# A change to a kernel

A Trainium2 kernel in Tile. Each change is traced through the code before it is run; then its result is given, and at the end why.

## The inputs

From the reference program:

~~~python
D_MODEL = 2048
BATCH = 1
SEQ = 256
DEPTH = 2
DEC_BATCH = 1
DEC_SEQ = 64
PAST_LEN = 512
CHUNK = 64
N_EVEN = (DEPTH + 1) // 2
N_ODD = DEPTH // 2
MLA_HEADS = 8
Q_RANK = 512
KV_RANK = 512
NOPE_DIM = 128
ROPE_DIM = 64
V_DIM = 128
ROPE_THETA = 10000.0
MLA_SCALE = (NOPE_DIM + ROPE_DIM) ** -0.5
MLA_QBLK = 128
MASK_NEG = -1e30
POOL_WINDOWS = (2, 4, 8, 16)
POOL_GROUPS = len(POOL_WINDOWS)
POOL_WIDTH = D_MODEL - MLA_HEADS * V_DIM
POOL_GROUP_DIM = POOL_WIDTH // POOL_GROUPS
POOL_KEEP = max(POOL_WINDOWS) - 1
IN_EVEN = Q_RANK + KV_RANK + ROPE_DIM + POOL_WIDTH
C_HEADS = 16
HEAD_F = 128
HEAD_I = D_MODEL // C_HEADS
C_FDIM = C_HEADS * HEAD_F
C_IDIM = C_HEADS * HEAD_I
IN_ODD = 2 * C_FDIM + 2 * C_IDIM
HGRN_BLK = 32
F_MIN = 1e-30
D_FF = 5632
CONV_W = 3
EPS = 1e-6
kernel_name = "mla_pool_hgrn2_convffn_stream_step"
F32 = jnp.float32
~~~

The reference program's inputs, by name, type and shape:

~~~text
x_prompt: float32 [1, 256, 2048]
x_sample: float32 [1, 64, 2048]
cache_mla_latent: float32 [1, 1, 512, 512]
cache_mla_krope: float32 [1, 1, 512, 64]
state_pool: float32 [1, 1, 15, 1024]
state_hgrn: float32 [1, 1, 16, 128, 128]
state_ffn_conv: float32 [2, 1, 2, 11264]
g_mix: float32 [2, 2048]
g_ffn: float32 [2, 2048]
g_final: float32 [2048]
w_in_a: float32 [1, 2048, 2112]
g_qa: float32 [1, 512]
w_qb: float32 [1, 512, 1536]
g_kva: float32 [1, 512]
w_uk: float32 [1, 512, 8, 128]
w_uv: float32 [1, 512, 8, 128]
w_pool: float32 [1, 4, 256, 256]
pool_scale: float32 [1, 1024]
w_out_a: float32 [1, 2048, 2048]
w_in_c: float32 [1, 2048, 8192]
lb_param: float32 [1, 2048]
g_onorm: float32 [1, 128]
w_out_c: float32 [1, 2048, 2048]
w_up: float32 [2, 2048, 11264]
conv_w: float32 [2, 3, 11264]
conv_b: float32 [2, 11264]
w_down: float32 [2, 5632, 2048]
~~~

## The kernel

This version passes the check below. Parts that the changes do not touch are left out, as marked.

~~~python
import numpy as np
import concourse.bacc as bacc
import concourse.bass as bass
import concourse.tile as tile
from concourse import mybir
from concourse.bass_utils import run_bass_kernel_spmd
F32 = mybir.dt.float32
F32R = mybir.dt.float32r
U8 = mybir.dt.uint8
AF = mybir.ActivationFunctionType
ALU = mybir.AluOpType
AX = mybir.AxisListType
P = 128
D = 2048
KD = D // P
LP, LS = 256, 64
T = LP + LS
PAST = 512
NKEY = T + PAST
DFF = 5632
MFF = DFF // P
QF = 11
NQ = MFF // QF
HEADS = 8
RD = 64
SCALE = (128 + RD) ** -0.5
CHEADS = 16
EPS = 1e-6
F_MIN = 1e-30
WINDOWS = (2, 4, 8, 16)
KEEP = 15
SUB = 8
CH = 8
RAW = 4
AHEAD = 3
NTILES = 6160
V_MIX, V_FFN, V_FIN, V_QA, V_KVA, V_PS, V_LB, V_ON, V_CNT, NV = 0, 32, 64, 80, 84, 88, 96, 112, 113, 129
LEVELS = (1, 2, 4, 8, 16, 32, 64)
class Trunk:
    def __init__(self, nc, tc, io):
        self.nc, self.tc, self.io = nc, tc, io
        self.order = []
        self.uid = 0
        self.pending = []
        self.bgs = []
        self.next_hi = self.next_lo = 0
    def name(self, s="t"):
        self.uid += 1
        return f"{s}{self.uid}"
    def psum(self):
        return self.ps.tile([P, 512], F32, tag="ps", name=self.name("ps"))
    def quad(self, dt=F32):
        return self.qp.tile([P, 4, T], dt, tag="q", name=self.name("q"))
    def tmp(self, tag, shape, dt=F32, bufs=2, pool=None):
        return (pool or self.tp).tile(shape, dt, tag=tag, bufs=bufs, name=self.name(tag))
    def load_chunk(self, c):
        if c * CH >= NTILES:
            return
        t = self.wp.tile([P, CH, P], F32, tag="raw", bufs=RAW, name=self.name("raw"))
        self.nc.sync.dma_start(t, self.io["w"][c].rearrange("p (t m) -> p t m", t=CH))
        self.raw[c] = t
    def split_hi(self, s):
        per = CH // SUB
        c, o = s // per, (s % per) * SUB
        hi = self.wp.tile([P, SUB, P], F32R, tag="whi", bufs=AHEAD + 1, name=self.name("whi"))
        self.nc.scalar.copy(hi, self.raw[c][:, o:o + SUB])
        self.whl[s] = [hi, None]
    def split_lo(self, s):
        per = CH // SUB
        c, o = s // per, (s % per) * SUB
        lo = self.wp.tile([P, SUB, P], F32R, tag="wlo", bufs=AHEAD + 1, name=self.name("wlo"))
        self.nc.vector.tensor_tensor(lo, self.raw[c][:, o:o + SUB], self.whl[s][0].bitcast(F32), op=ALU.subtract)
        self.whl[s][1] = lo
        if o + SUB == CH:
            del self.raw[c]
            self.load_chunk(c + RAW)
    def start_stream(self):
        self.raw, self.whl = {}, {}
        for c in range(RAW):
            self.load_chunk(c)
    def split_ahead(self, hi, lo):
        last = NTILES // SUB - 1
        while self.next_hi <= min(hi, last):
            self.split_hi(self.next_hi)
            self.next_hi += 1
        while self.next_lo <= min(lo, last):
            self.split_lo(self.next_lo)
            self.next_lo += 1
    def next_w(self, key, k, m):
        n = len(self.order)
        self.order.append((key, k, m))
        s, i = divmod(n, SUB)
        if i == 0:
            self.whl.pop(s - 1, None)
            self.split_ahead(s + AHEAD, s + AHEAD - 1)
        if i == 5:
            self.split_ahead(-1, s + AHEAD)
        hi, lo = self.whl[s]
        return hi[:, i], lo[:, i]
    def later(self, tiles, fn):
        self.pending.append([tiles, fn])
    def flush(self):
        while self.pending:
            todo, self.pending = self.pending, []
            for _, fn in todo:
                fn()
    def tick(self):
        for e in self.pending:
            e[0] -= 1
        due = [e for e in self.pending if e[0] <= 0]
        if due:
            self.pending = [e for e in self.pending if e[0] > 0]
            for e in due:
                e[1]()
        for e in list(self.bgs):
            e[1] -= 1
            if e[1] <= 0:
                self.step_bg(e)
    def add_bg(self, gen, delay):
        self.bgs.append([gen, delay])
    def step_bg(self, e):
        try:
            e[1] = next(e[0])
        except StopIteration:
            self.bgs.remove(e)
    def drain_bg(self):
        while self.bgs:
            self.step_bg(self.bgs[0])
    def mm(self, acc, key, k, m, xs, first, last):
        wh, wl = self.next_w(key, k, m)
        xh, xl = xs
        t = self.nc.tensor
        t.matmul(acc, wh, xh, start=first, stop=False)
        t.matmul(acc, wh, xl, start=False, stop=False)
        t.matmul(acc, wl, xh, start=False, stop=last)
        self.tick()
    def gemm(self, key, ms, ks, xs, evac, first=1, rest=1, tail=0, on_k=None, before=None):
        groups = [ms[:first]]
        i = first
        while i < len(ms):
            groups.append(ms[i:i + rest])
            i += rest
        for gi, g in enumerate(groups):
            accs = [self.psum()[:, :T] for _ in g]
            if gi == 0 and tail:
                steps = [(j, k) for j in range(len(g)) for k in ks[:-tail]]
                steps += [(j, k) for j in range(len(g)) for k in ks[-tail:]]
            else:
                steps = [(j, k) for k in ks for j in range(len(g))]
            for j, k in steps:
                if gi == 0 and on_k is not None and j == 0:
                    on_k(k)
                self.mm(accs[j], key, k, g[j], xs(k), k == ks[0], k == ks[-1])
            if gi == 0 and before is not None:
                before()
            for j, m in enumerate(g):
                evac(m, accs[j])
    def split_scaled(self, hi, lo, src, g, wait=0):
        self.nc.scalar.activation(hi, src, AF.Copy, scale=g)
        self.soon(wait, lambda: self.nc.vector.scalar_tensor_tensor(
            lo, src, g, hi.bitcast(F32), op0=ALU.mult, op1=ALU.subtract))
    def split_plain(self, hi, lo, src, wait=0):
        self.nc.scalar.copy(hi, src)
        self.soon(wait, lambda: self.nc.vector.tensor_tensor(lo, src, hi.bitcast(F32), op=ALU.subtract))
    def soon(self, wait, fn):
        if wait:
            self.later(wait, fn)
        else:
            fn()
    def new_ssq(self):
        return self.cp.tile([P, T], F32, tag="ssq", bufs=2, name=self.name("ssq"))
    def add_sq(self, ssq, src, first, wait=0):
        nc = self.nc
        if first:
            nc.scalar.activation(ssq, src, AF.Square)
        else:
            sq = self.cp.tile([P, T], F32, tag="sq", bufs=2, name=self.name("sq"))
            nc.scalar.activation(sq, src, AF.Square)
            self.soon(wait, lambda: nc.vector.tensor_add(ssq, ssq, sq))
    def std(self, ssq, n):
        p = self.psum()[:, :T]
        self.nc.tensor.matmul(p, self.ones, ssq, start=True, stop=True)
        std = self.cp.tile([P, T], F32, tag="std", bufs=1, name=self.name("std"))
        self.nc.scalar.activation(std, p, AF.Sqrt, bias=self.eps, scale=1.0 / n)
        return std
    def rstd(self, std, tag="rstd", bufs=2):
        r = self.cp.tile([P, T], F32, tag=tag, bufs=bufs, name=self.name(tag))
        self.nc.vector.reciprocal(r, std)
        return r
    def vec(self, i):
        return self.vecs[:, i:i + 1]
    def xt(self, k):
        return self.x[k // 4][:, k % 4]
    def begin_norm(self, gbase):
        self.xh = [self.quad(F32R) for _ in range(4)]
        self.xl = [self.quad(F32R) for _ in range(4)]
        self.ssq = self.new_ssq()
        self.gbase = gbase
    def prep(self, k, wait=2):
        src = self.xt(k)
        self.split_scaled(self.xh[k // 4][:, k % 4], self.xl[k // 4][:, k % 4], src, self.vec(self.gbase + k), wait)
        self.add_sq(self.ssq, src, k == 0, wait)
    def end_norm(self):
        std = self.std(self.ssq, D)
        def end():
            self.r = self.rstd(std)
        self.later(3, end)
    def spread(self, held, evac, start=4, step=4):
        self.later(start, self.end_norm)
        for i, (m, acc) in enumerate(held):
            self.later(start + 7 + step * i, lambda m=m, acc=acc: evac(m, acc))
    def xs(self, k):
        return self.xh[k // 4][:, k % 4], self.xl[k // 4][:, k % 4]
    def add_x(self, m, acc):
        self.nc.vector.tensor_add(self.xt(m), acc, self.xt(m))
    def run(self):
        nc, tc, io = self.nc, self.tc, self.io
        with (
            tc.tile_pool(name="cp", bufs=1) as self.cp,
            tc.tile_pool(name="wp", bufs=1) as self.wp,
            tc.tile_pool(name="qp", bufs=20) as self.qp,
            tc.tile_pool(name="ps", bufs=8, space=bass.MemoryType.PSUM) as self.ps,
        ):
            cp = self.cp
            self.vecs = cp.tile([P, NV], F32, name="vecs")
# ... lines 226 to 231 left out
            self.mats = cp.tile([P, 3, P], F32, name="mats")
            nc.gpsimd.dma_start(self.mats, io["mats"])
            self.ones, self.ident, self.perm = (self.mats[:, i] for i in range(3))
            self.eps = cp.tile([P, 1], F32, name="eps")
# ... lines 236 to 242 left out
    def layer0(self):
        nc, tc, io = self.nc, self.tc, self.io
        with tc.tile_pool(name="l0", bufs=1) as self.tp:
            tp = self.tp
            self.latT = tp.tile([P, 4, NKEY], F32, name="latT")
            self.kpe = tp.tile([P, NKEY], F32, name="kpe")
            self.latn = tp.tile([P, 7, 512], F32, name="latn")
            self.rope = tp.tile([P, 2, T], F32, name="rope")
# ... lines 251 to 256 left out
            with tc.tile_pool(name="l0a", bufs=1) as self.sp:
                ys = self.project()
                self.flush()
            with tc.tile_pool(name="l0b", bufs=1) as self.sp:
                self.attention(ys)
    def project(self):
        nc, io = self.nc, self.io
        poolst = self.sp.tile([P, 8, KEEP], F32, name="poolst")
        poolout = self.sp.tile([P, 8, 2, KEEP], F32, name="poolout")
# ... lines 266 to 271 left out
        def on_k(k):
            if k + 3 < KD:
                self.prep(k + 3)
        ckv = self.quad()
        st = {}
        def evac_kv(m, acc):
            if m == 0:
                st["ssq"] = self.new_ssq()
            nc.vector.tensor_tensor(ckv[:, m], acc, self.r, op=ALU.mult)
            self.add_sq(st["ssq"], ckv[:, m], m == 0, 2)
        pre = []
# ... lines 283 to 285 left out
        def evac_rope(m, acc):
            kr = self.tmp("kr", [P, T], bufs=1)
            nc.vector.tensor_tensor(kr, acc, self.r, op=ALU.mult)
            self.later(4, lambda: self.rotate(kr, [(self.kpe[:, :T], slice(0, P))]))
            self.later(8, lambda: nc.gpsimd.dma_start(io["o_kpe"], self.kpe[:RD, :T]))
        self.gemm("rope", [0], list(range(KD)), self.xs, evac_rope)
        def lat_std():
            st["std"] = self.std(st["ssq"], 512)
        def lat_norm():
            rkv = self.rstd(st["std"], tag="rkv", bufs=1)
            for m in range(4):
                nc.vector.scalar_tensor_tensor(
                    self.latT[:, m, :T], ckv[:, m], self.vec(V_KVA + m), rkv, op0=ALU.mult, op1=ALU.mult)
            nc.gpsimd.dma_start(io["o_lat"], self.latT[:, :, :T])
        def lat_tr(i, n):
            p = self.psum()
            for m in range(4):
                nc.tensor.transpose(p[:, m * P:(m + 1) * P], self.latT[:, m, i * P:(i + 1) * P], self.ident)
            nc.scalar.copy(self.latn[:n, i], p[:n])
# ... lines 305 to 309 left out
        sq = {}
        def evac_q(m, acc):
            if m == 0:
                sq["ssq"] = self.new_ssq()
                sq["h"], sq["l"] = self.quad(F32R), self.quad(F32R)
            nc.vector.tensor_tensor(cq[:, m], acc, self.r, op=ALU.mult)
            self.add_sq(sq["ssq"], cq[:, m], m == 0, 2)
            self.split_scaled(sq["h"][:, m], sq["l"][:, m], cq[:, m], self.vec(V_QA + m), 2)
        self.gemm("q", list(range(4)), list(range(KD)), self.xs, evac_q)
        def q_std():
            sq["std"] = self.std(sq["ssq"], 512)
        def q_norm():
            self.rq = self.rstd(sq["std"], tag="rq", bufs=1)
# ... lines 323 to 327 left out
        NE = KEEP + LP + KEEP + LS
# ... lines 329 to 356 left out
        def evac_p(m, acc):
            self.split_scaled(yh[m // 4][:, m % 4], yl[m // 4][:, m % 4], acc, self.vec(V_PS + m))
# ... lines 359 to 362 left out
        def ys(k):
            k -= 8
            return yh[k // 4][:, k % 4], yl[k // 4][:, k % 4]
# ... lines 366 to 374 left out
        for dst, rows in outs:
# ... lines 376 to 380 left out
    def attention(self, yp):
        nc, tc, io = self.nc, self.tc, self.io
        def pool_half(a, b, **kw):
            self.gemm("wo_a", list(range(a, b)), list(range(8, 16)), yp, self.add_x, **kw)
        pool_half(0, 6, first=2, tail=2)
# ... lines 386 to 393 left out
        tiles = [(u, i, min(P, n - i * P)) for u, n in ((4, 576), (0, 64), (1, 128), (2, 192), (3, 256))
                 for i in range(-(-n // P))]
        qn = self.qn
        def part_a(j):
            s = {}
            qt = self.quad(F32R).rearrange("p (a h) t -> p a h t", a=2)
            def evac_n(m, acc):
                q = self.tmp("qn", [P, T], pool=self.sp)
                nc.vector.tensor_tensor(q, acc, self.rq, op=ALU.mult)
                self.split_plain(qt[:, 0, m % 2], qt[:, 1, m % 2], q)
            def evac_r(m, acc):
                kr = self.tmp("kr", [P, T], bufs=1)
                nc.vector.tensor_tensor(kr, acc, self.rq, op=ALU.mult)
                b = bd[j % 2]
                self.later(5, lambda: self.rotate(
                    kr, [(b[0:64, :, 0:64], slice(0, 64)), (b[64:128, :, 64:128], slice(64, 128))]))
# ... lines 410 to 414 left out
            for hh in range(2):
                h = 2 * j + hh
                def evac_l(m, acc, hh=hh):
                    dst = ql[m // 2][:, m % 2, :, hh]
                    src = acc.rearrange("p (c q) -> p c q", q=64)
                    if m % 2:
                        nc.scalar.copy(dst, src)
                    else:
                        nc.vector.tensor_copy(dst, src)
# ... lines 424 to 429 left out
            def norm(u, v, o, n):
                if u == 4:
                    nc.vector.tensor_add(v[:, 4:5], v[:, 4:5], v[:, 5:6])
                nc.vector.reciprocal(v[:, 6:7], v[:, 4:5])
                nc.vector.tensor_scalar_mul(pq[:, o:o + n], pq[:, o:o + n], v[:, 6:7])
# ... lines 435 to 458 left out
        def part_d(j, pq):
            pt = self.tmp("pt", [P, len(tiles), P], bufs=1, pool=self.sp)
            for b in range(0, len(tiles), 4):
                g = tiles[b:b + 4]
                p = self.psum()
                for i, (u, kt, n) in enumerate(g):
                    o = off[u] + kt * P
                    nc.tensor.transpose(p[:, i * P:(i + 1) * P], pq[:, o:o + P], self.ident)
                nc.vector.tensor_copy(pt[:, b:b + len(g)], p[:, :len(g) * P].rearrange("p (i q) -> p i q", q=P))
            return pt
        def part_e(j, pt):
            oh = [self.quad(F32R) for _ in range(2)]
            ol = [self.quad(F32R) for _ in range(2)]
            finish = lambda: None
            for u in units:
                mine = [(i, kt, n) for i, (uu, kt, n) in enumerate(tiles) if uu == u]
                p = self.psum()
                for r in range(4):
                    for x, (i, kt, n) in enumerate(mine):
                        rows, lt = slice(0, n), (2 + kt if u == 4 else kt)
                        nc.tensor.matmul(p[:, r * P:(r + 1) * P], self.latn[rows, lt, r * P:(r + 1) * P],
                                         pt[rows, i], start=x == 0, stop=x == len(mine) - 1)
                pv = p.rearrange("p (r h q) -> p r h q", r=4, h=2)
                parts = [(t[:, :, u * 64:(u + 1) * 64] for t in (oh[hh], ol[hh])) for hh in range(2)]
                parts = [(hh, *x) for hh, x in enumerate(parts)]
                for hh, dh, dl in parts:
                    nc.scalar.copy(dh, pv[:, :, hh])
                finish()
                def finish(parts=parts, pv=pv):
                    for hh, dh, dl in parts:
                        nc.vector.tensor_tensor(dl, pv[:, :, hh], dh.bitcast(F32), op=ALU.subtract)
            finish()
            return oh, ol
        def part_f(j, o):
            for hh in range(2):
                h = 2 * j + hh
                def evac(m, acc, h=h):
                    self.split_plain(yh[h // 4][:, h % 4], yl[h // 4][:, h % 4], acc)
                self.gemm(f"uv{h}", [0], list(range(4)), lambda k, hh=hh: (o[0][hh][:, k], o[1][hh][:, k]), evac)
        ql = part_a(0)
        pool_half(6, 10)
        pq = part_b(0, ql)
        pool_half(10, 12)
        prev = None
        for j in range(4):
            ql = part_a(j + 1) if j < 3 else None
            pt = part_d(j, pq)
            if j == 0:
                pool_half(12, KD)
            if prev is not None:
                part_f(j - 1, prev)
            if j < 3:
                pq = part_b(j + 1, ql)
            prev = part_e(j, pt)
        ys = lambda k: (yh[k // 4][:, k % 4], yl[k // 4][:, k % 4])
        accs = [self.psum()[:, :T] for _ in range(4)]
        for k in range(6):
            for m in range(4):
                self.mm(accs[m], "wo_a", k, m, ys(k), k == 0, False)
        part_f(3, prev)
        self.begin_norm(V_FFN)
        def evac(m, acc):
            self.add_x(m, acc)
            self.prep(m)
        acc4 = self.psum()[:, :T]
        for k in range(6):
            self.mm(acc4, "wo_a", k, 4, ys(k), k == 0, False)
        for m in range(4):
            for k in (6, 7):
                self.mm(accs[m], "wo_a", k, m, ys(k), False, k == 7)
            evac(m, accs[m])
        for k in (6, 7):
            self.mm(acc4, "wo_a", k, 4, ys(k), False, k == 7)
        evac(4, acc4)
        self.gemm("wo_a", list(range(5, KD)), list(range(8)), ys, evac)
        self.flush()
    def ffn(self, l, next_g):
        nc, tc, io = self.nc, self.tc, self.io
        with tc.tile_pool(name=f"ffn{l}", bufs=1) as self.tp:
            cw = self.tp.tile([P, 2 * MFF, 6], F32, name=self.name("cw"))
            nc.gpsimd.dma_start(cw, io["conv"][l])
            cs = self.tp.tile([P, 2 * MFF, 2, 2], F32, name=self.name("cs"))
            NE = 4 + T
            held = {}
            def conv(m, acc):
                hx = self.tmp("hx", [P, NE], bufs=4)
                nc.gpsimd.memset(hx[:, 0:2], 0.0)
                nc.gpsimd.tensor_copy(hx[:, 2 + LP:4 + LP], cw[:, m, 4:6])
                nc.vector.tensor_tensor(hx[:, 2:2 + LP], acc[:, :LP], self.r[:, :LP], op=ALU.mult)
                nc.vector.tensor_tensor(hx[:, 4 + LP:], acc[:, LP:], self.r[:, LP:], op=ALU.mult)
                nc.gpsimd.tensor_copy(cs[:, m, 0], hx[:, LP:LP + 2])
                nc.gpsimd.tensor_copy(cs[:, m, 1], hx[:, NE - 2:])
                c = self.tmp("c", [P, NE - 2], bufs=4)
                nc.scalar.activation(c, hx[:, 2:], AF.Identity, bias=cw[:, m, 3:4], scale=cw[:, m, 2:3])
                return hx, c
            def taps(m, hx, c):
                nc.vector.scalar_tensor_tensor(c, hx[:, 1:NE - 1], cw[:, m, 1:2], c, op0=ALU.mult, op1=ALU.add)
                nc.vector.scalar_tensor_tensor(c, hx[:, :NE - 2], cw[:, m, 0:1], c, op0=ALU.mult, op1=ALU.add)
            def evac_up(m, acc):
                hx, c = conv(m, acc)
                def rest_a():
                    taps(m, hx, c)
                    s = self.tmp("sa", [P, NE - 2])
                    nc.scalar.activation(s, c, AF.Silu)
                    held[m] = s
                def rest_b(uh=uh, ul=ul):
                    taps(m, hx, c)
                    s = held.pop(m - MFF)
                    u = self.tmp("u", [P, T])
                    nc.vector.tensor_tensor(u[:, :LP], s[:, :LP], c[:, :LP], op=ALU.mult)
                    nc.vector.tensor_tensor(u[:, LP:], s[:, LP + 2:], c[:, LP + 2:], op=ALU.mult)
                    i = (m - MFF) % QF
                    self.split_plain(uh[i // 4][:, i % 4], ul[i // 4][:, i % 4], u, 2)
                self.later(2, rest_a if m < MFF else rest_b)
            for q in range(NQ):
                uh = [self.quad(F32R) for _ in range(3)]
                ul = [self.quad(F32R) for _ in range(3)]
                ms = [m for j in range(QF) for m in (q * QF + j, MFF + q * QF + j)]
                if q == 0:
                    pre = []
                    def hold(m, acc):
                        pre.append((m, acc))
                    self.gemm(f"up{l}", ms[:4], list(range(KD)), self.xs, hold, first=4)
                    self.spread(pre, evac_up)
                    self.gemm(f"up{l}", ms[4:], list(range(KD)), self.xs, evac_up)
                else:
                    self.gemm(f"up{l}", ms, list(range(KD)), self.xs, evac_up)
                last = q == NQ - 1
                if last:
                    nc.gpsimd.dma_start(io["o_conv"][l], cs)
                    if next_g is not None:
                        self.begin_norm(next_g)
                    else:
                        self.ssq = self.new_ssq()
                def evac_down(m, acc):
                    self.add_x(m, acc)
                    if last:
                        if next_g is not None:
                            self.prep(m)
                        else:
                            self.add_sq(self.ssq, self.xt(m), m == 0)
                us = lambda k, q=q: (uh[(k - q * QF) // 4][:, (k - q * QF) % 4],
                                     ul[(k - q * QF) // 4][:, (k - q * QF) % 4])
                self.gemm(f"down{l}", list(range(KD)), list(range(q * QF, (q + 1) * QF)), us, evac_down,
                          first=2, tail=1)
            self.flush()
    def layer1(self):
        nc, tc, io = self.nc, self.tc, self.io
        with tc.tile_pool(name="l1", bufs=1) as self.tp:
            tp = self.tp
            self.masks = tp.tile([P, 8, T], U8, name="masks")
            for i in range(8):
                t = self.tmp("ht", [P, T])
                nc.gpsimd.dma_start(t, io["masks"][i])
                nc.gpsimd.tensor_copy(self.masks[:, i], t)
            lbs = tp.tile([P, 4, CHEADS], F32, name="lbs")
            lb, oml = lbs[:, 0], lbs[:, 1]
            e, rs = lbs[:, 2], lbs[:, 3]
            src = self.vecs[:, V_LB:V_LB + CHEADS]
            nc.vector.tensor_sub(e, src, src)
            nc.scalar.activation(e, e, AF.Exp)
            nc.vector.reciprocal(rs, e)
            nc.vector.tensor_mul(rs, e, rs)
            nc.vector.tensor_sub(lb, rs, rs)
            nc.vector.tensor_scalar(lb, lb, 0.0, 1.0, op0=ALU.max, op1=ALU.min)
            nc.vector.tensor_scalar(oml, lb, -1.0, 1.0, op0=ALU.mult, op1=ALU.add)
            self.oh = [self.quad(F32R) for _ in range(4)]
            self.ol = [self.quad(F32R) for _ in range(4)]
            cur = {}
            def evac(i, acc):
                h, kind = divmod(i, 4)
                d = cur[h]
                t = self.tmp("hv" if kind == 1 else "ht", [P, T], bufs=2)
                nc.vector.tensor_tensor(t, acc, self.r, op=ALU.mult)
                if kind == 1:
                    d["v"] = t
                    return
                s = self.tmp("hs", [P, T], bufs=2)
                nc.scalar.activation(s, t, AF.Sigmoid)
                def rest_f():
                    nc.vector.tensor_scalar(t, s, oml[:, h:h + 1], lb[:, h:h + 1], op0=ALU.mult, op1=ALU.add)
                    d["f"] = self.tmp("hf", [P, T], bufs=2)
                    d["k"] = self.tmp("hk", [P, T], bufs=3)
                    nc.vector.tensor_scalar_max(d["f"], t, F_MIN)
                    nc.vector.tensor_scalar(d["k"], t, -1.0, 1.0, op0=ALU.mult, op1=ALU.add)
                def rest_qg():
                    n = "hq" if kind == 2 else "hg"
                    d[n] = self.tmp(n, [P, T], bufs=kind)
                    nc.vector.tensor_tensor(d[n], t, s, op=ALU.mult)
                self.later(4, rest_qg if kind else rest_f)
            ks = list(range(KD))
            for h in range(CHEADS):
                cur[h] = {}
                ms = [4 * h + i for i in range(4)]
                if h == 0:
                    pre = []
                    self.gemm("in_c", ms, ks, self.xs, lambda m, acc: pre.append((m, acc)), first=4)
                    self.spread(pre, evac)
                else:
                    self.gemm("in_c", ms, ks, self.xs, evac)
                self.add_bg(self.hgrn(h, cur[h]), 32 if h == 0 else 10)
            ys = lambda k: (self.oh[k // 4][:, k % 4], self.ol[k // 4][:, k % 4])
            self.gemm("wo_c", list(range(KD)), list(range(8)), ys, self.add_x)
            self.drain_bg()
            self.begin_norm(V_FFN + KD)
            def evac2(m, acc):
                self.add_x(m, acc)
                self.prep(m)
            self.gemm("wo_c", list(range(KD)), list(range(8, 16)), ys, evac2)
            self.flush()
    def hgrn(self, h, d):
        nc, io = self.nc, self.io
        q, k, f, v, g = d["hq"], d["k"], d["f"], d["v"], d["hg"]
        s0 = self.tmp("s0", [P, P], bufs=2)
        nc.gpsimd.dma_start(s0, io["s0"][h])
        WIN = ((0, 0, P), (P, P, P), (LP, LP - LS, LS))
        at = self.tmp("at", [P, T], bufs=2)
        nc.gpsimd.memset(at, 0.0)
        vt = self.tmp("vt", [P, 3, P], bufs=2)
        kt = self.tmp("kt", [P, 3, P], bufs=1)
        def turn(src, dst):
            p = self.psum()
            for i, (_, w, _) in enumerate(WIN):
                nc.tensor.transpose(p[:, i * P:(i + 1) * P], src[:, w:w + P], self.ident)
            nc.scalar.copy(dst, p[:, :3 * P].rearrange("p (i c) -> p i c", c=P))
        def level(kk, qq, n):
            p = self.psum()[:, :T]
            for c, w, m in WIN[:n]:
                nc.tensor.matmul(p[:, c:c + m], kk[:, w:w + P], qq[:, c:c + m], start=True, stop=True)
            return p
        def place(i, p, n):
            e = WIN[n - 1][0] + WIN[n - 1][2]
            nc.vector.copy_predicated(at[:, :e], self.masks[:, i, :e], p[:, :e])
        p = level(k, q, 3)
        q1 = self.tmp("hq1", [P, T], bufs=2)
        nc.vector.tensor_tensor(q1, q, f, op=ALU.mult)
        q = q1
        yield 2
        place(0, p, 3)
        turn(v, vt)
        yield 4
        tot = f
        for i, hb in enumerate(LEVELS):
            n = 2 if hb == 64 else 3
            e = LP if hb == 64 else T
            p = level(k, q, n)
            yield 2
            qv = q[:, :e].rearrange("p (b two h) -> p b two h", two=2, h=hb)
            kv = k[:, :e].rearrange("p (b two h) -> p b two h", two=2, h=hb)
            nb = e // (2 * hb)
            tv = tot[:, :2 * nb].rearrange("p (b two) -> p b two", two=2)
            nc.vector.tensor_tensor(qv[:, :, 1], qv[:, :, 1], tv[:, :, 0:1].to_broadcast([P, nb, hb]), op=ALU.mult)
            nc.vector.tensor_tensor(kv[:, :, 0], kv[:, :, 0], tv[:, :, 1:2].to_broadcast([P, nb, hb]), op=ALU.mult)
            nt = self.tmp(f"tot{hb}", [P, nb], bufs=2 if hb >= 32 else 1)
            nc.vector.tensor_tensor(nt, tv[:, :, 0], tv[:, :, 1], op=ALU.mult)
            place(i + 1, p, n)
            if hb == 32:
                tot_s = nt[:, 4:5]
            tot = nt
            yield 4
        turn(k, kt)
        yield 5
        st = self.psum()
        nc.tensor.matmul(st[:, 0:P], kt[:, 0], vt[:, 0], start=True, stop=True)
        nc.tensor.matmul(st[:, P:2 * P], kt[:, 1], vt[:, 1], start=True, stop=True)
        nc.tensor.matmul(st[:, 2 * P:3 * P], kt[LS:, 2], vt[LS:, 2], start=True, stop=True)
        s1 = self.tmp("s1", [P, P])
        so = self.tmp("so", [P, 2, P])
        nc.scalar.copy(s1, st[:, 0:P])
        yield 2
        nc.vector.scalar_tensor_tensor(so[:, 0], s1, tot[:, 1:2], st[:, P:2 * P], op0=ALU.mult, op1=ALU.add)
        nc.vector.scalar_tensor_tensor(so[:, 1], s0, tot_s, st[:, 2 * P:3 * P], op0=ALU.mult, op1=ALU.add)
        nc.gpsimd.dma_start(io["o_hgrn"][h], so)
        yield 3
        o = self.psum()[:, :T]
        nc.tensor.matmul(o[:, :P], vt[:, 0], at[:, :P], start=True, stop=True)
        nc.tensor.matmul(o[:, P:LP], vt[:, 1], at[:, P:LP], start=True, stop=False)
        nc.tensor.matmul(o[:, P:LP], s1, q[:, P:LP], start=False, stop=True)
        nc.tensor.matmul(o[:, LP:], vt[LS:, 2], at[LS:, LP:], start=True, stop=False)
        nc.tensor.matmul(o[:, LP:], s0, q[:, LP:], start=False, stop=True)
        sq = self.tmp("osq", [P, T], bufs=1)
        ob = self.tmp("ob", [P, T], bufs=1)
        nc.scalar.activation(sq, o, AF.Square)
        yield 2
        nc.vector.tensor_copy(ob, o)
        yield 3
        std = self.std(sq, P)
        yield 5
        r = self.rstd(std, tag="ro", bufs=1)
        nc.vector.tensor_tensor(ob, ob, r, op=ALU.mult)
        nc.vector.scalar_tensor_tensor(ob, ob, self.vec(V_ON), g, op0=ALU.mult, op1=ALU.mult)
        hi, lo = self.oh[h // 4][:, h % 4], self.ol[h // 4][:, h % 4]
        nc.scalar.copy(hi, ob)
        yield 3
        nc.vector.tensor_tensor(lo, ob, hi.bitcast(F32), op=ALU.subtract)
    def final(self):
        nc, io = self.nc, self.io
        r = self.rstd(self.std(self.ssq, D))
        for i in range(4):
            for j in range(4):
                nc.vector.scalar_tensor_tensor(
                    self.x[i][:, j], self.x[i][:, j], self.vec(V_FIN + 4 * i + j), r, op0=ALU.mult, op1=ALU.mult)
            nc.sync.dma_start(io["o_y"][i], self.x[i])
def constants():
    mats = np.zeros((P, 3, P), np.float32)
    mats[:, 0] = 1.0
    mats[:, 1] = np.eye(P, dtype=np.float32)
    for o in range(P):
        mats[o // 64 * 64 + (o % 64 + 32) % 64, 2, o] = 1.0
    inv = (10000.0 ** (-np.arange(0, RD, 2) / RD)).astype(np.float32)
    pos = np.concatenate([np.arange(LP), PAST + np.arange(LS)]).astype(np.float32)
    ang = (pos[:, None] * inv[None, :]).astype(np.float64)
    c, s = np.cos(ang).astype(np.float32).T, np.sin(ang).astype(np.float32).T
    rope = np.stack([np.concatenate([c, c, c, c]), np.concatenate([-s, s, -s, s])], axis=1)
    masks = np.zeros((8, P, T), np.float32)
    a = np.arange(P)
    block = np.zeros((8, P, P), bool)
    block[0] = np.eye(P, dtype=bool)
    for i, hb in enumerate(LEVELS):
        sb, tb = a[:, None] // hb, a[None, :] // hb
        block[i + 1] = (sb % 2 == 0) & (tb == sb + 1)
    for i in range(8):
        masks[i, :, :P] = masks[i, :, P:LP] = block[i]
        if i < 7:
            masks[i, LS:, LP:] = block[i][LS:, LS:]
    return mats, np.ascontiguousarray(rope), masks
def columns(v):
    return np.asarray(v, np.float32).reshape(-1, P).T
def kernel(x_prompt, x_sample, cache_mla_latent, cache_mla_krope, state_pool, state_hgrn, state_ffn_conv,
           g_mix, g_ffn, g_final, w_in_a, g_qa, w_qb, g_kva, w_uk, w_uv, w_pool, pool_scale, w_out_a,
           w_in_c, lb_param, g_onorm, w_out_c, w_up, conv_w, conv_b, w_down):
    A = np.asarray
    mats, rope, masks = constants()
    xT = np.concatenate([A(x_prompt)[0], A(x_sample)[0]]).T
    cl, ck = A(cache_mla_latent)[0, 0], A(cache_mla_krope)[0, 0]
    sp = A(state_pool)[0, 0]
    sc = A(state_ffn_conv)[:, 0]
    cw, cb = A(conv_w), A(conv_b)
    conv = np.concatenate([cw, cb[:, None], sc], axis=1)
    wi = A(w_in_a)[0]
    wq = A(w_qb)[0].reshape(512, HEADS, 128 + RD)
    mat = {
        "q": wi[:, :512], "kv": wi[:, 512:1024], "rope": np.concatenate([wi[:, 1024:1088]] * 2, axis=1),
        "z": wi[:, 1088:],
        "qb": np.concatenate([wq[:, :, :128].reshape(512, -1), wq[:, :, 128:].reshape(512, -1)], axis=1),
        "wo_a": A(w_out_a)[0], "in_c": None, "wo_c": A(w_out_c)[0],
    }
    wc = A(w_in_c)[0].reshape(D, 4, CHEADS, P)
    mat["in_c"] = wc[:, [1, 2, 0, 3]].transpose(0, 2, 1, 3).reshape(D, -1)
    for g in range(4):
        mat[f"pool{g}"] = A(w_pool)[0, g]
    for h in range(HEADS):
        mat[f"uk{h}"] = A(w_uk)[0, :, h].T
        mat[f"uv{h}"] = A(w_uv)[0, :, h]
    for l in range(2):
        mat[f"up{l}"], mat[f"down{l}"] = A(w_up)[l], A(w_down)[l]
    vecs = np.concatenate([
        columns(A(g_mix)), columns(A(g_ffn)), columns(g_final), columns(A(g_qa)[0]), columns(A(g_kva)[0]),
        columns(A(pool_scale)[0]), columns(A(lb_param)[0]), columns(A(g_onorm)[0]),
        np.broadcast_to((1.0 / np.arange(1, 17)).astype(np.float32), (P, 16)),
    ], axis=1)
    latn = np.zeros((640, 512), np.float32)
    latn[LS:LS + PAST] = cl
    ins = {
        "x": xT.reshape(4, 4, P, T).transpose(0, 2, 1, 3),
        "vecs": vecs, "mats": mats, "rope": rope, "masks": masks,
        "poolst": sp.T.reshape(8, P, KEEP).transpose(1, 0, 2),
        "latT": cl.T.reshape(4, P, PAST).transpose(1, 0, 2),
        "kpe": np.concatenate([ck.T, ck.T]),
        "latn": latn.reshape(5, P, 512).transpose(1, 0, 2),
        "conv": conv.reshape(2, 6, 2 * MFF, P).transpose(0, 3, 2, 1),
        "s0": A(state_hgrn)[0, 0],
    }
    outs = {
        "o_y": (4, P, 4, T), "o_lat": (P, 4, T), "o_kpe": (RD, T), "o_pool": (P, 8, 2, KEEP),
        "o_conv": (2, P, 2 * MFF, 2, 2), "o_hgrn": (CHEADS, P, 2, P),
    }
    nc = bacc.Bacc("TRN2", target_bir_lowering=False, num_devices=1)
    ins = {n: np.ascontiguousarray(a) for n, a in ins.items()}
    io = {n: nc.dram_tensor(n, a.shape, mybir.dt.from_np(a.dtype), kind="ExternalInput").ap() for n, a in ins.items()}
    io["w"] = nc.dram_tensor("w", (NTILES // CH, P, CH * P), F32, kind="ExternalInput").ap()
    for n, s in outs.items():
        io[n] = nc.dram_tensor(n, s, F32, kind="ExternalOutput").ap()
    with tile.TileContext(nc) as tc:
        with tc.manual_schedule():
            trunk = Trunk(nc, tc, io)
            trunk.run()
    w = np.empty((NTILES // CH, P, CH, P), np.float32)
    for n, (key, k, m) in enumerate(trunk.order):
        w[n // CH, :, n % CH] = mat[key][k * P:(k + 1) * P, m * P:(m + 1) * P]
    ins["w"] = w.reshape(NTILES // CH, P, CH * P)
    r = run_bass_kernel_spmd(nc, [ins], core_ids=[0]).results[0]
    y = r["o_y"].transpose(0, 2, 1, 3).reshape(D, T).T
    lat = r["o_lat"].transpose(1, 0, 2).reshape(512, T).T
    kpe = r["o_kpe"].T
    pool = r["o_pool"].transpose(2, 3, 1, 0).reshape(2, KEEP, 1024)
    cv = r["o_conv"].transpose(3, 0, 4, 2, 1).reshape(2, 2, 2, 2 * DFF)
    hg = r["o_hgrn"].transpose(2, 0, 1, 3)
    C = np.ascontiguousarray
    return (
        C(y[None, :LP]), C(y[None, LP:]),
        C(lat[None, None, :LP]), C(kpe[None, None, :LP]), C(pool[0][None, None]), C(hg[0][None, None]),
        C(cv[0][:, None]),
        C(lat[None, None, LP:]), C(kpe[None, None, LP:]), C(pool[1][None, None]), C(hg[1][None, None]),
        C(cv[1][:, None]),
    )
~~~

## The check

Each version is built for the chip and then run in the instruction-level simulator with its race detector on. The run must end, and the outputs must be finite and agree with the reference within bounds. A version can fail by a data race, a semaphore race, a deadlock, NaN or inf, wrong values, a read of memory that it has not written, or a refusal by the build. The simulator fills memory that was never written with NaN and refuses most reads of bytes that still belong to an earlier tile. Tile gives a tile its slot at its first write; tiles of one tag take their slots in the order in which the code first writes them, while other ready work may be reordered; a deadlock over slots is found when the kernel is built. The race detector takes semaphore waits and drains, with what follows from them, as order. Queue order serves between TensorE's matmuls and transposes, except in the row-tile case below; on another engine it does not order a compute instruction's write after an earlier compute instruction's read, whatever the distance. It also counts as data races, when nothing orders them, two engines on one PSUM bank and 32-partition quadrant, reads included; two matmuls from different row tiles of one tiling mode into one bank and quadrant; and two Pool instructions in which different Q7 cores both read or both write the same 16 partitions, the cores being counted from each operand's start partition. A wait on an engine's compute instruction covers its earlier compute instructions. Most reads of SBUF or PSUM bytes last written under another tensor's name are refused, padding included.

## Change 1, to the kernel above

~~~diff
--- before.py
+++ after.py
@@ -606,11 +606,12 @@
         nc, tc, io = self.nc, self.tc, self.io
         with tc.tile_pool(name="l1", bufs=1) as self.tp:
             tp = self.tp
-            self.masks = tp.tile([P, 8, T], U8, name="masks")
-            for i in range(8):
-                t = self.tmp("ht", [P, T])
-                nc.gpsimd.dma_start(t, io["masks"][i])
-                nc.gpsimd.tensor_copy(self.masks[:, i], t)
+            self.masks = tp.tile([P, 8, P], U8, name="masks")
+            t = self.tmp("hs", [P, 8, P], bufs=1)
+            nc.gpsimd.dma_start(t, io["masks"])
+            nc.gpsimd.tensor_copy(self.masks, t)
+            self.qz = tp.tile([P, 2, P], F32, name="qz")
+            nc.gpsimd.memset(self.qz, 0.0)
             lbs = tp.tile([P, 4, CHEADS], F32, name="lbs")
             lb, oml = lbs[:, 0], lbs[:, 1]
             e, rs = lbs[:, 2], lbs[:, 3]
@@ -626,37 +627,44 @@
             self.ol = [self.quad(F32R) for _ in range(4)]
             cur = {}
             def evac(i, acc):
-                h, kind = divmod(i, 4)
-                d = cur[h]
-                t = self.tmp("hv" if kind == 1 else "ht", [P, T], bufs=2)
-                nc.vector.tensor_tensor(t, acc, self.r, op=ALU.mult)
-                if kind == 1:
-                    d["v"] = t
+                pr, kind, hh = i // 8, i % 8 // 2, i % 2
+                d = cur[pr]
+                n = ("hf", "hq", "hv", "hg")[kind]
+                if not hh:
+                    d[n] = self.tmp(n, [P, 2 * T], bufs=2 if kind < 2 else 1)
+                t = d[n]
+                if not hh:
+                    nc.vector.tensor_tensor(t[:, :T], acc, self.r, op=ALU.mult)
                     return
-                s = self.tmp("hs", [P, T], bufs=2)
+                nc.vector.tensor_tensor(t[:, T + LS:], acc[:, :LP], self.r[:, :LP], op=ALU.mult)
+                nc.vector.tensor_tensor(t[:, T:T + LS], acc[:, LP:], self.r[:, LP:], op=ALU.mult)
+                if kind == 2:
+                    return
+                s = self.tmp("hs", [P, 2 * T], bufs=1)
                 nc.scalar.activation(s, t, AF.Sigmoid)
                 def rest_f():
-                    nc.vector.tensor_scalar(t, s, oml[:, h:h + 1], lb[:, h:h + 1], op0=ALU.mult, op1=ALU.add)
-                    d["f"] = self.tmp("hf", [P, T], bufs=2)
-                    d["k"] = self.tmp("hk", [P, T], bufs=3)
-                    nc.vector.tensor_scalar_max(d["f"], t, F_MIN)
-                    nc.vector.tensor_scalar(d["k"], t, -1.0, 1.0, op0=ALU.mult, op1=ALU.add)
+                    k = d["hk"] = self.tmp("hk", [P, 2 * T], bufs=2)
+                    for j in range(2):
+                        h, c = 2 * pr + j, slice(j * T, (j + 1) * T)
+                        nc.vector.tensor_scalar(s[:, c], s[:, c], oml[:, h:h + 1], lb[:, h:h + 1],
+                                                op0=ALU.mult, op1=ALU.add)
+                    nc.vector.tensor_scalar_max(t, s, F_MIN)
+                    nc.vector.tensor_scalar(k, s, -1.0, 1.0, op0=ALU.mult, op1=ALU.add)
                 def rest_qg():
-                    n = "hq" if kind == 2 else "hg"
-                    d[n] = self.tmp(n, [P, T], bufs=kind)
-                    nc.vector.tensor_tensor(d[n], t, s, op=ALU.mult)
-                self.later(4, rest_qg if kind else rest_f)
+                    nc.vector.tensor_tensor(t, t, s, op=ALU.mult)
+                self.later(5, rest_qg if kind else rest_f)
             ks = list(range(KD))
-            for h in range(CHEADS):
-                cur[h] = {}
-                ms = [4 * h + i for i in range(4)]
-                if h == 0:
+            for pr in range(CHEADS // 2):
+                cur[pr] = {}
+                ms = [8 * pr + i for i in range(8)]
+                if pr == 0:
                     pre = []
-                    self.gemm("in_c", ms, ks, self.xs, lambda m, acc: pre.append((m, acc)), first=4)
+                    self.gemm("in_c", ms[:4], ks, self.xs, lambda m, acc: pre.append((m, acc)), first=4)
                     self.spread(pre, evac)
                 else:
-                    self.gemm("in_c", ms, ks, self.xs, evac)
-                self.add_bg(self.hgrn(h, cur[h]), 32 if h == 0 else 10)
+                    self.gemm("in_c", ms[:4], ks, self.xs, evac)
+                self.add_bg(self.hgrn(pr, cur[pr]), 32 if pr == 0 else 11)
+                self.gemm("in_c", ms[4:], ks, self.xs, evac)
             ys = lambda k: (self.oh[k // 4][:, k % 4], self.ol[k // 4][:, k % 4])
             self.gemm("wo_c", list(range(KD)), list(range(8)), ys, self.add_x)
             self.drain_bg()
@@ -666,91 +674,119 @@
                 self.prep(m)
             self.gemm("wo_c", list(range(KD)), list(range(8, 16)), ys, evac2)
             self.flush()
-    def hgrn(self, h, d):
+    def hgrn(self, pr, d):
         nc, io = self.nc, self.io
-        q, k, f, v, g = d["hq"], d["k"], d["f"], d["v"], d["hg"]
-        s0 = self.tmp("s0", [P, P], bufs=2)
-        nc.gpsimd.dma_start(s0, io["s0"][h])
-        WIN = ((0, 0, P), (P, P, P), (LP, LP - LS, LS))
-        at = self.tmp("at", [P, T], bufs=2)
+        NW = 5
+        q, k, f = d["hq"], d["hk"], d["hf"]
+        s0 = self.tmp("s0", [P, 2, P], bufs=1)
+        nc.gpsimd.dma_start(s0, io["s0"][2 * pr:2 * pr + 2].rearrange("h d v -> d h v"))
+        at = self.tmp("at", [P, NW, P], bufs=1)
         nc.gpsimd.memset(at, 0.0)
-        vt = self.tmp("vt", [P, 3, P], bufs=2)
-        kt = self.tmp("kt", [P, 3, P], bufs=1)
-        def turn(src, dst):
-            p = self.psum()
-            for i, (_, w, _) in enumerate(WIN):
-                nc.tensor.transpose(p[:, i * P:(i + 1) * P], src[:, w:w + P], self.ident)
-            nc.scalar.copy(dst, p[:, :3 * P].rearrange("p (i c) -> p i c", c=P))
-        def level(kk, qq, n):
-            p = self.psum()[:, :T]
-            for c, w, m in WIN[:n]:
-                nc.tensor.matmul(p[:, c:c + m], kk[:, w:w + P], qq[:, c:c + m], start=True, stop=True)
-            return p
-        def place(i, p, n):
-            e = WIN[n - 1][0] + WIN[n - 1][2]
-            nc.vector.copy_predicated(at[:, :e], self.masks[:, i, :e], p[:, :e])
-        p = level(k, q, 3)
-        q1 = self.tmp("hq1", [P, T], bufs=2)
-        nc.vector.tensor_tensor(q1, q, f, op=ALU.mult)
-        q = q1
+        def win(t, w):
+            return t[:, w * P:(w + 1) * P]
+        def five(fn):
+            a, b = self.psum(), self.psum()
+            for w in range(NW):
+                fn(a[:, w * P:(w + 1) * P] if w < 4 else b[:, :P], w)
+            return a.rearrange("p (w c) -> p w c", c=P), b[:, :P].rearrange("p (w c) -> p w c", c=P)
+        def level(skip=None):
+            def one(o, w):
+                if w != skip:
+                    nc.tensor.matmul(o, win(k, w), win(q, w), start=True, stop=True)
+            return five(one)
+        def place(i, p, skip=None):
+            spans = ((0, 4, 0), (4, 5, 1)) if skip is None else ((0, 2, 0), (3, 4, 0), (4, 5, 1))
+            for a, b, j in spans:
+                src = p[j][:, a:b] if j == 0 else p[j]
+                nc.vector.copy_predicated(at[:, a:b], self.masks[:, i:i + 1].to_broadcast([P, b - a, P]), src)
+        def turn(src, name):
+            dst = self.tmp(name, [P, NW, P], bufs=1)
+            a, b = five(lambda o, w: nc.tensor.transpose(o, win(src, w), self.ident))
+            nc.scalar.copy(dst[:, :4], a)
+            nc.scalar.copy(dst[:, 4:], b)
+            return dst
+        p = level()
         yield 2
-        place(0, p, 3)
-        turn(v, vt)
+        nc.vector.tensor_tensor(q, q, f, op=ALU.mult)
+        place(0, p)
         yield 4
         tot = f
         for i, hb in enumerate(LEVELS):
-            n = 2 if hb == 64 else 3
-            e = LP if hb == 64 else T
-            p = level(k, q, n)
+            p = level(2 if hb == 64 else None)
             yield 2
-            qv = q[:, :e].rearrange("p (b two h) -> p b two h", two=2, h=hb)
-            kv = k[:, :e].rearrange("p (b two h) -> p b two h", two=2, h=hb)
-            nb = e // (2 * hb)
-            tv = tot[:, :2 * nb].rearrange("p (b two) -> p b two", two=2)
-            nc.vector.tensor_tensor(qv[:, :, 1], qv[:, :, 1], tv[:, :, 0:1].to_broadcast([P, nb, hb]), op=ALU.mult)
-            nc.vector.tensor_tensor(kv[:, :, 0], kv[:, :, 0], tv[:, :, 1:2].to_broadcast([P, nb, hb]), op=ALU.mult)
-            nt = self.tmp(f"tot{hb}", [P, nb], bufs=2 if hb >= 32 else 1)
+            nb = 2 * T // (2 * hb)
+            qv, kv = (t.rearrange("p (b two h) -> p b two h", two=2, h=hb) for t in (q, k))
+            tv = tot.rearrange("p (b two) -> p b two", two=2)
+            for a, b in ((0, 2), (3, 5)) if hb == 64 else ((0, nb),):
+                qs, kl = qv[:, a:b, 1], kv[:, a:b, 0]
+                nc.vector.tensor_tensor(qs, qs, tv[:, a:b, 0:1].to_broadcast([P, b - a, hb]), op=ALU.mult)
+                nc.vector.tensor_tensor(kl, kl, tv[:, a:b, 1:2].to_broadcast([P, b - a, hb]), op=ALU.mult)
+            nt = self.tmp(f"tot{hb}", [P, nb], bufs=1)
             nc.vector.tensor_tensor(nt, tv[:, :, 0], tv[:, :, 1], op=ALU.mult)
-            place(i + 1, p, n)
+            place(i + 1, p, 2 if hb == 64 else None)
             if hb == 32:
-                tot_s = nt[:, 4:5]
+                ts = nt
             tot = nt
             yield 4
-        turn(k, kt)
+        kt = turn(k, "kt")
+        nc.gpsimd.tensor_copy(self.qz[:, 0, :LS], q[:, LP:T])
+        nc.gpsimd.tensor_copy(self.qz[:, 1, LS:], q[:, T:T + LS])
+        yield 2
+        vt = turn(d["hv"], "vt")
         yield 5
-        st = self.psum()
-        nc.tensor.matmul(st[:, 0:P], kt[:, 0], vt[:, 0], start=True, stop=True)
-        nc.tensor.matmul(st[:, P:2 * P], kt[:, 1], vt[:, 1], start=True, stop=True)
-        nc.tensor.matmul(st[:, 2 * P:3 * P], kt[LS:, 2], vt[LS:, 2], start=True, stop=True)
-        s1 = self.tmp("s1", [P, P])
-        so = self.tmp("so", [P, 2, P])
-        nc.scalar.copy(s1, st[:, 0:P])
+        sa, sb = self.psum(), self.psum()
+        for j in range(2):
+            for i in range(2):
+                w = 3 * j + i
+                nc.tensor.matmul(sa[:, (2 * i + j) * P:(2 * i + j + 1) * P], kt[:, w], vt[:, w], start=True, stop=True)
+            r = slice(j * LS, (j + 1) * LS)
+            nc.tensor.matmul(sb[:, j * P:(j + 1) * P], kt[r, 2], vt[r, 2], start=True, stop=True)
+        s1 = self.tmp("s1", [P, 2, P], bufs=1)
+        so = self.tmp("so", [P, 2, 2, P], bufs=1)
+        nc.scalar.copy(s1, sa[:, :2 * P].rearrange("p (j v) -> p j v", v=P))
         yield 2
-        nc.vector.scalar_tensor_tensor(so[:, 0], s1, tot[:, 1:2], st[:, P:2 * P], op0=ALU.mult, op1=ALU.add)
-        nc.vector.scalar_tensor_tensor(so[:, 1], s0, tot_s, st[:, 2 * P:3 * P], op0=ALU.mult, op1=ALU.add)
-        nc.gpsimd.dma_start(io["o_hgrn"][h], so)
+        for j in range(2):
+            nc.vector.scalar_tensor_tensor(so[:, j, 0], s1[:, j], tot[:, 3 * j + 1:3 * j + 2],
+                                           sa[:, (2 + j) * P:(3 + j) * P], op0=ALU.mult, op1=ALU.add)
+            nc.vector.scalar_tensor_tensor(so[:, j, 1], s0[:, j], ts[:, 4 + j:5 + j],
+                                           sb[:, j * P:(j + 1) * P], op0=ALU.mult, op1=ALU.add)
+        nc.gpsimd.dma_start(io["o_hgrn"][2 * pr:2 * pr + 2].rearrange("h d a v -> d h a v"), so)
         yield 3
-        o = self.psum()[:, :T]
-        nc.tensor.matmul(o[:, :P], vt[:, 0], at[:, :P], start=True, stop=True)
-        nc.tensor.matmul(o[:, P:LP], vt[:, 1], at[:, P:LP], start=True, stop=False)
-        nc.tensor.matmul(o[:, P:LP], s1, q[:, P:LP], start=False, stop=True)
-        nc.tensor.matmul(o[:, LP:], vt[LS:, 2], at[LS:, LP:], start=True, stop=False)
-        nc.tensor.matmul(o[:, LP:], s0, q[:, LP:], start=False, stop=True)
-        sq = self.tmp("osq", [P, T], bufs=1)
-        ob = self.tmp("ob", [P, T], bufs=1)
-        nc.scalar.activation(sq, o, AF.Square)
+        def out(o, w):
+            nc.tensor.matmul(o, at[:, w], vt[:, w], start=True, stop=w in (0, 3))
+            if w in (1, 4):
+                nc.tensor.matmul(o, win(q, w), s1[:, w // 3], start=False, stop=True)
+            if w == 2:
+                for j in range(2):
+                    nc.tensor.matmul(o, self.qz[:, j], s0[:, j], start=False, stop=j == 1)
+        oa, ob = five(out)
+        on = self.tmp("on", [P, NW, P], bufs=1)
+        nc.scalar.activation(on[:, :4], oa, AF.Square)
+        nc.scalar.activation(on[:, 4:], ob, AF.Square)
+        yield 4
+        st = self.tmp("ost", [P, 3, 8], bufs=1)
+        nc.vector.reduce_sum(st[:, 0, :NW], on, axis=AX.X)
+        nc.scalar.activation(st[:, 1, :NW], st[:, 0, :NW], AF.Sqrt, bias=self.eps, scale=1.0 / P)
+        yield 5
+        nc.vector.reciprocal(st[:, 2, :NW], st[:, 1, :NW])
+        for o, a, b in ((oa, 0, 4), (ob, 4, 5)):
+            nc.vector.tensor_tensor(on[:, a:b], o, st[:, 2, a:b].unsqueeze(2).to_broadcast([P, b - a, P]), op=ALU.mult)
+        yield 5
+        ya, yb = five(lambda o, w: nc.tensor.transpose(o, on[:, w], self.ident))
         yield 2
-        nc.vector.tensor_copy(ob, o)
+        g = d["hg"].rearrange("p (w c) -> p w c", c=P)
+        for y, a, b in ((ya, 0, 4), (yb, 4, 5)):
+            nc.vector.scalar_tensor_tensor(g[:, a:b], y, self.vec(V_ON), g[:, a:b], op0=ALU.mult, op1=ALU.mult)
+        g = d["hg"]
+        parts = []
+        for j, (c, o, n) in enumerate(((0, 0, T), (T + LS, 0, LP), (T, LP, LS))):
+            h = 2 * pr + (j > 0)
+            parts.append((self.oh[h // 4][:, h % 4, o:o + n], self.ol[h // 4][:, h % 4, o:o + n], g[:, c:c + n]))
+        for hi, lo, src in parts:
+            nc.scalar.copy(hi, src)
         yield 3
-        std = self.std(sq, P)
-        yield 5
-        r = self.rstd(std, tag="ro", bufs=1)
-        nc.vector.tensor_tensor(ob, ob, r, op=ALU.mult)
-        nc.vector.scalar_tensor_tensor(ob, ob, self.vec(V_ON), g, op0=ALU.mult, op1=ALU.mult)
-        hi, lo = self.oh[h // 4][:, h % 4], self.ol[h // 4][:, h % 4]
-        nc.scalar.copy(hi, ob)
-        yield 3
-        nc.vector.tensor_tensor(lo, ob, hi.bitcast(F32), op=ALU.subtract)
+        for hi, lo, src in parts:
+            nc.vector.tensor_tensor(lo, src, hi.bitcast(F32), op=ALU.subtract)
     def final(self):
         nc, io = self.nc, self.io
         r = self.rstd(self.std(self.ssq, D))
@@ -770,17 +806,12 @@
     ang = (pos[:, None] * inv[None, :]).astype(np.float64)
     c, s = np.cos(ang).astype(np.float32).T, np.sin(ang).astype(np.float32).T
     rope = np.stack([np.concatenate([c, c, c, c]), np.concatenate([-s, s, -s, s])], axis=1)
-    masks = np.zeros((8, P, T), np.float32)
     a = np.arange(P)
-    block = np.zeros((8, P, P), bool)
-    block[0] = np.eye(P, dtype=bool)
+    masks = np.zeros((P, 8, P), np.float32)
+    masks[:, 0] = np.eye(P)
     for i, hb in enumerate(LEVELS):
         sb, tb = a[:, None] // hb, a[None, :] // hb
-        block[i + 1] = (sb % 2 == 0) & (tb == sb + 1)
-    for i in range(8):
-        masks[i, :, :P] = masks[i, :, P:LP] = block[i]
-        if i < 7:
-            masks[i, LS:, LP:] = block[i][LS:, LS:]
+        masks[:, i + 1] = (sb % 2 == 0) & (tb == sb + 1)
     return mats, np.ascontiguousarray(rope), masks
 def columns(v):
     return np.asarray(v, np.float32).reshape(-1, P).T
@@ -804,7 +835,7 @@
         "wo_a": A(w_out_a)[0], "in_c": None, "wo_c": A(w_out_c)[0],
     }
     wc = A(w_in_c)[0].reshape(D, 4, CHEADS, P)
-    mat["in_c"] = wc[:, [1, 2, 0, 3]].transpose(0, 2, 1, 3).reshape(D, -1)
+    mat["in_c"] = wc[:, [1, 0, 2, 3]].reshape(D, 4, 8, 2, P).transpose(0, 2, 1, 3, 4).reshape(D, -1)
     for g in range(4):
         mat[f"pool{g}"] = A(w_pool)[0, g]
     for h in range(HEADS):
~~~

### Trace

1. The hunks, in order:
- `layer1` head: `masks` becomes `[P, 8, P]` U8, staged through tag "hs" (bufs=1). New tile `qz`, zeroed on GpSimd.
- `evac` and its loop: heads go in pairs, in tiles `[P, 2*T]` (hf, hq, hk bufs=2; hv, hg, hs bufs=1). `hgrn` starts after `ms[:4]`, with delay 32 or 11.
- `hgrn`: five windows of 128 columns and two "ps" tiles per `five`. New PSUM tiles `sa`, `sb`. New tags "on", "ost"; hq1, osq, ob and ro go. The output is formed transposed and turned back.
- `constants`: `masks` is `(P, 8, P)`.
- `mat["in_c"]`: column tiles are ordered pair, kind, head.

2. Weight order. The old order `[1, 2, 0, 3]` fed kinds f, v, q, g, so source 1 = f, 2 = v, 0 = q, 3 = g. The new `[1, 0, 2, 3]` gives f, q, v, g, matching `("hf", "hq", "hv", "hg")`. After the transpose the tile index is 8·pr + 2·kind + hh, which `i // 8, i % 8 // 2, i % 2` inverts. The tile count stays 64·16, so `NTILES` holds.

3. Layout. Head A's prompt is columns 0:256 and its sample 256:320. Head B's sample is 320:384 and its prompt 384:640. Windows 0, 1 belong to A, windows 3, 4 to B, and window 2 holds both samples. All 640 columns are written before the `Sigmoid`, which runs only at hh = 1. `rest_f` uses `slice(j*T, (j+1)*T)`, one head each.

4. Do the names exist when `hgrn` reads them? Ticks are counted from the end of `ms[:4]`.
- pr = 0: `self.r` is set at 7. Evacuations run at 11, 15, 19, 23, `rest_f` at 20 and `rest_qg` at 28. `hgrn` starts at 32.
- pr = 1..7: the last `rest_qg` is at 5 and the start at 11.
- The yields put `turn(d["hv"])` at start + 50 and the use of `d["hg"]` at start + 76. hv is complete at tick 32 and hg at 69. The earliest uses are ticks 61 and 87.
- The generator ends at start + 79, at most tick 111. The next pair first writes hv at 144 and hg at 176, and its `hgrn` starts at 139. The bufs=1 tags never have two live tiles.
- "hs" is written at 15 and last read at 20, then written again at 23. The staging tile is released by `tensor_copy(self.masks, t)`.
- pr = 7 ends at tick 90, inside the first `wo_c` gemm, which reads only heads 0 to 7.

5. PSUM slots, eight in all. For pr = 0 there are four held accumulators, the m = 4 accumulator and the `std` tile: six. All four held ones are evacuated by tick 23, before the first `five`. Later, one accumulator lives beside one or two pairs. `oa`, `ob` are last read at start + 69, before `ya`, `yb` are written at start + 74. No cycle over slots appears.

6. SBUF bytes per partition. `qp` takes 20 × 5120 = 102400 and `wp` 3 × 16384 = 49152. The printed `cp` tiles take about 13600. `l1` takes masks 1024, hs 4096, qz 1024, lbs 256, hf/hq/hk 15360, hv/hg 5120, s0 1024, at/kt/vt 7680, tot 2540, s1 1024, so 2048, on 2560, ost 96, which sums to 43852. The total is 209004 against roughly 212992. Part of `run` is left out, but the net growth is about 1.5 KiB once "ro" is removed, so the printed tiles fit.

7. Unwritten reads. At hb = 64 `level(2)` leaves columns 256:384 of its first bank unwritten, and the spans `(0, 2, 0), (3, 4, 0), (4, 5, 1)` avoid them. `at` is zeroed first. `qz` is zeroed whole before its halves are overwritten, always with the same partitions on the same cores. `st` is read only on `:NW`. GpSimd touches SBUF only, and each VectorE instruction has one PSUM input.

8. Values. For hb ≤ 32 the mask pairs blocks inside one 64-column half, so window 2 never mixes heads. At hb = 32, `nt` has 10 columns, and `ts[:, 4 + j]` covers 256:320 and 320:384, the two samples. `tot[:, 3*j + 1]` picks windows 1 and 4. In `out`, `at[s, t]` is stationary and gives `o[t, v]`. For w = 2 the two `qz` matmuls add one head each, the other half being zero. Each window's group closes before the next `start=True` in that bank. `q *= f` now follows the level-0 matmuls in place; Tile tracks that write-after-read on the tile.

9. Two engines on one bank. `sa` is read by ScalarE (`copy(s1, ...)`) and later by VectorE; `oa` by ScalarE (`Square`) and then by VectorE. Tile serialises two different engines on the same bank of one tile, which covers both cases.

10. The state matmuls. The old code had one 64-row matmul per bank, `kt[LS:, 2], vt[LS:, 2]`. The new loop has `r = slice(j * LS, (j + 1) * LS)` and `matmul(sb[:, j * P:(j + 1) * P], kt[r, 2], vt[r, 2], ...)`.
- j = 0: operands on partitions 0:64, output `sb[:, 0:128]`, all 128 partitions.
- j = 1: operands on partitions 64:128, output `sb[:, 128:256]`, all 128 partitions.

The Trainium skill, "TensorE: Matmul & The Clock Gate", states that the row position of a tile follows the operands' start partition. These are therefore row tiles 0 and 64 of the same 64-row mode. `sb` is one `[P, 512]` fp32 tile, one bank, and both matmuls write all four quadrants. The Trainium skill, "PSUM — Partial Sum Buffer", states that different row tiles may not access one bank at once, that software must synchronise them, and that disjoint columns of the bank still collide.

11. Does anything order the two? Between them stand only two full-array matmuls into `sa`, and queue order does not count across row tiles. Tile gives two TensorE instructions queue order only. The waits available to the j = 1 matmul are on the ScalarE copies of `kt` and `vt` and on the slot's earlier owner, all of which precede the j = 0 matmul. The first readers of `sb` are the `scalar_tensor_tensor` lines after `yield 2`, issued after both writes. No semaphore or drain lies between the pair, which first occurs at pr = 0, tick 32 + 55 = 87.

12. Remaining places. `turn`, `level` and `out` use 128-row operands throughout. The `s0` and `o_hgrn` DMAs have matching shapes with contiguous 128-element rows. On the broadcast U8 mask in `copy_predicated` the Trainium skill does not say; its shape equals that of the output and the source.

13. Weighing. Slots, space, initialisation and values close on printed lines. One fault is certain on every schedule: two matmuls from different row tiles write bank `sb` with no wait between them. A refusal of a broadcast operand at build would come earlier but has no printed support. The run is expected to stop with a data race on `sb` in the first pair.

Verdict before the run: it fails with a data race (chance of passing: 10 in 100).

### Result

The version failed with a data race.

~~~text
PsumBankConflict: PSUM bank conflict (core 0): PE WRITE(ps1999_14254) and the earlier PE WRITE(ps1999_14254) both use PSUM bank 0, partitions 0-31, and nothing orders them: the earlier instruction is PE instruction #9171 and engine PE is only synchronized with PE instructions through #9153. PSUM collision: two Tensor Engine matmuls from different row tiles (stationary operands at SBUF partitions 0 and 64, tiling mode 64x128) write the same PSUM bank quadrant (partitions 0-127 and 0-127) without ordering. The PE array runs different row tiles of one tiling mode concurrently; on trn2 this is NRT error 1004 (PSUM_COLLISION) at 4 or more fp32 columns per matmul and silently wrong sums at 1-2 columns.
Prior Instruction I-14257 :  PE Matmult wait:S[DVE_49]>=1423 out=[dt.float32@ps1999_14254_set:[[512, 128], [1, 128]]] in=[dt.float32@vt1993_14224_set+256:[[640, 64], [1, 128]], dt.float32@kt1987_14201_set+256:[[640, 64], [1, 128]]] start_tensor_calc=True stop_tensor_calc=True tile_size=(64, 128) tile_position=(0, 0) 
Current Instruction I-14260 :  PE Matmult out=[dt.float32@ps1999_14254_set+128:[[512, 128], [1, 128]]] in=[dt.float32@vt1993_14224_set+41216:[[640, 64], [1, 128]], dt.float32@kt1987_14201_set+41216:[[640, 64], [1, 128]]] start_tensor_calc=True stop_tensor_calc=True tile_size=(64, 128) tile_position=(64, 0)  update:S[PE_49]++1
~~~

## Trying a fix

Steps 10 and 11 found this fault. I-14257 at tile_position (0, 0) is the j = 0 matmul and I-14260 at (64, 0), output offset +128, is the j = 1 one; both write `sb`, here ps1999. PE is synchronized only through #9153, before #9171.

~~~diff
--- before.py
+++ after.py
@@ -735,5 +735,5 @@
         vt = turn(d["hv"], "vt")
         yield 5
-        sa, sb = self.psum(), self.psum()
+        sa, sb = self.psum(), [self.psum() for _ in range(2)]
         for j in range(2):
             for i in range(2):
@@ -741,5 +741,5 @@
                 nc.tensor.matmul(sa[:, (2 * i + j) * P:(2 * i + j + 1) * P], kt[:, w], vt[:, w], start=True, stop=True)
             r = slice(j * LS, (j + 1) * LS)
-            nc.tensor.matmul(sb[:, j * P:(j + 1) * P], kt[r, 2], vt[r, 2], start=True, stop=True)
+            nc.tensor.matmul(sb[j][:, :P], kt[r, 2], vt[r, 2], start=True, stop=True)
         s1 = self.tmp("s1", [P, 2, P], bufs=1)
         so = self.tmp("so", [P, 2, 2, P], bufs=1)
@@ -750,5 +750,5 @@
                                            sa[:, (2 + j) * P:(3 + j) * P], op0=ALU.mult, op1=ALU.add)
             nc.vector.scalar_tensor_tensor(so[:, j, 1], s0[:, j], ts[:, 4 + j:5 + j],
-                                           sb[:, j * P:(j + 1) * P], op0=ALU.mult, op1=ALU.add)
+                                           sb[j][:, :P], op0=ALU.mult, op1=ALU.add)
         nc.gpsimd.dma_start(io["o_hgrn"][2 * pr:2 * pr + 2].rearrange("h d a v -> d h a v"), so)
         yield 3
~~~

Each row tile now writes its own PSUM tile, and two live tiles never share a bank. The state step holds three tiles instead of two. Pairs do not overlap, since one ends at tick 111 and the next starts at 139, so with the gemm accumulators the count stays below eight. Values and SBUF are unchanged. What remains is a hidden fault in the output code after the state matmuls, which the first run never reached. Chance of passing: 87 in 100.

The patched version passed the check.

The run confirms that the two state matmuls pass once each has its own PSUM tile, and that the later output code, which the first run had not reached, holds in the simulator; the patched version was not run on a chip. The patch cures the fault without making either matmul of the pair wait for the other. It gives up one more PSUM slot during the state step and no part of the change. The printed code shows no other place to mend.

## Why change 1 failed

The deciding rule comes from the message and from the PSUM page that step 10 names: different row tiles of one tiling mode may not write one bank and quadrant at once, and software must keep them apart. Before the change, the 64-row matmuls of `hgrn` all started at `LS`, so they shared one row tile and queue order served.

The same page reports error 1004 for overlapping writes of this kind at 4 or more fp32 columns (this kernel not run on a chip).

The trace in hindsight. Steps 10 and 11 decided it. Step 6 holds in "net growth is about 1.5 KiB": the old `l1` tiles sum to 40976 bytes and the new to 43852, so growth is 2876, or 1596 with "ro" (1280) gone. Its total of 209004 rested on an estimated `cp` and on left-out lines of `run`; the result shows that the build found space. The ticks of steps 4, 5 and 11 recount correctly. The doubt of steps 12 and 13 is settled for the build and simulator only: the broadcast U8 mask was accepted, and the patched version ran to the end with values within bounds.

To carry over. When a change issues matmuls on partition slices shorter than 128 rows, list each one's start partition and its PSUM tile. Two different start partitions of one tiling mode writing one bank and quadrant need to be kept apart, for example by a wait or an explicit drain between them, separate PSUM tiles, or a zero-padded 128-row matmul; disjoint columns do not help.
